# A change to a kernel

A Trainium2 kernel in raw Bass. Each change is traced through the code before it is run; then its result is given, and at the end why.

## The inputs

From the reference program:

~~~python
D_MODEL = 1024
BATCH = 1
SEQ = 256
DEPTH = 2
D_MIX = D_MODEL
HEAD_DIM = 64
A_HEADS = 6
A_DIM = A_HEADS * HEAD_DIM
IDX_HEADS = 4
IDX_DIM = 64
TOPK_MAX = 256
Q_BLOCK = 128
B_HEADS = 6
B_DK = 64
B_DV = 64
B_DIM = B_HEADS * B_DV
HGRN_CHUNK = 64
C_GROUPS = 4
C_DIM = D_MIX - A_DIM - B_DIM
C_GROUP_DIM = C_DIM // C_GROUPS
C_CHUNK = 128
ROPE_THETA = 10000.0
F_DENSE = 2816
N_EXPERTS = 8
TOP_K = 2
F_EXPERT = 3584
N_DENSE = (DEPTH + 1) // 2
N_MOE = DEPTH // 2
EPS = 1e-6
IN_WIDTHS = (A_DIM, HEAD_DIM, HEAD_DIM, IDX_HEADS * IDX_DIM, IDX_DIM, IDX_HEADS, B_HEADS * B_DK, B_HEADS * B_DK, B_HEADS * B_DV, B_HEADS * B_DV, 2 * C_DIM)
IN_DIM = sum(IN_WIDTHS)
N_HEADS = 16
HEAD_DIM_2 = D_MODEL // N_HEADS
HD = N_HEADS * HEAD_DIM_2
ROT_DIM = HEAD_DIM_2 // 4
ROPE_THETA_2 = 500000.0
N_KV_GROUPS = 2
HEADS_PER_GROUP = N_HEADS // N_KV_GROUPS
CMP_LEN = 32
CMP_STRIDE = 16
CMP_HIDDEN = 256
SLC_LEN = 64
SLC_TOPK = 16
WIN = 512
D_FF = 2816
CONV_W = 3
RMS_EPS = 1e-6
def setup_inputs(seed=0):
    out = dict(first_inputs(seed))
    for name, value in second_inputs(seed + 1).items():
        if name != "x":
            out[name + "_2"] = value
    return out
def setup_inputs(seed=0):
    import zlib
    import numpy as np
    out = dict(_drawn_inputs(seed))
    spreads = {}
    factors = {'hgrn_out_norm': 5.776,
     'gmlp_vnorm_g': 6.969,
     'gmlp_vnorm_b': 5.397,
     'gmlp_b_s': 8.0,
     'a_norm_2': 4.771,
     'a_b_f_2': 2.905,
     'a_q_gain_2': 8.0,
     'a_k_gain_2': 7.431,
     'kv_norm_2': 8.0,
     'kc_pe_2': 8.0,
     'vc_pe_2': 62.87,
     'kc_gain_2': 22.422,
     'ks_gain_2': 8.0,
     'kw_gain_2': 8.0,
     'b_norm_2': 8.0,
     'b_b_gate_2': 47.689,
     'b_q_gain_2': 8.0,
     'f_norm_2': 2.732,
     'f_conv_b_2': 5.722}
    for name, (base, spread) in spreads.items():
        noise = np.random.default_rng([zlib.crc32(name.encode()), seed]).standard_normal(out[name].shape)
        drawn = base * np.exp(spread * noise) if base else spread * noise
        out[name] = __import__('jax').numpy.asarray(drawn.astype(out[name].dtype))
    for name, factor in factors.items():
        out[name] = (out[name] * factor).astype(out[name].dtype)
    return out
~~~

## The kernel

This version passes the check below. Parts that the changes do not touch are left out, as marked.

~~~python
from contextlib import ExitStack, contextmanager
import numpy as np
import concourse.bass as bass
from concourse import mybir
F32 = mybir.dt.float32
F32R = mybir.dt.float32r
I32 = mybir.dt.int32
U32 = mybir.dt.uint32
ALU = mybir.AluOpType
ACT = mybir.ActivationFunctionType
AX = mybir.AxisListType
P = 128
D = 1024
KC = D // P
T = 256
TB = T // P
HD = 64
EPS = 1e-6
NEG = -1e30
GONE = -3e38
TOPK = 64
A_HEADS, IDX_HEADS = 6, 4
B_HEADS = 6
BD = B_HEADS * HD
C_DIM, C_GROUPS = 256, 4
IN_DIM = 2884
# ... lines 27 to 34 left out
FG = 512
# ... lines 36 to 41 left out
AQ, AK, AV, IQ, IK, IW, BQ, BF, BI, BG, CU = 0, 384, 448, 512, 768, 832, 836, 1220, 1604, 1988, 2372
C_ID = 0
C_M01 = C_ID + 128
# ... lines 45 to 52 left out
C_END = C_LM + LEVELS * P
# ... lines 54 to 85 left out
        self.parts, self.nth, self.first, self.last, self._at = [], [], [], [], []
        n = 0
        for kind, nh, W, turn in parts:
# ... lines 89 to 113 left out
    def got(self, sem, k=1):
        self.waited[sem] = self.waited.get(sem, 0) + k
        return self._value(self.waited[sem], sem)
    def sent(self, sem, k=1):
        self.signalled[sem] = self.signalled.get(sem, 0) + k
        return self._value(self.signalled[sem], sem)
    @contextmanager
    def loop(self, n, rates):
        before = (dict(self.waited), dict(self.signalled))
# ... lines 123 to 131 left out
def build(nc, a, consts, out):
    with ExitStack() as ctx:
        def semaphore(name):
            return ctx.enter_context(nc.semaphore(name))
# ... lines 136 to 154 left out
        overflow_pass, main_pass = Routed("over"), Routed("main")
        raw_full = [semaphore(f"raw_full{r}") for r in range(RAW)]
# ... lines 157 to 163 stand in the diff
        conv_free = semaphore("conv_free")
        cmp_free = semaphore("cmp_free")
        w_used = semaphore("w_used")
# ... lines 167 to 178 left out
        heads_tr = semaphore("heads_tr")
# ... lines 180 to 185 left out
        sines = semaphore("sines")
# ... lines 187 to 189 left out
        lb_diff = semaphore("lb_diff")
        lb_exp = semaphore("lb_exp")
        lb_sum = semaphore("lb_sum")
        lb_ln = semaphore("lb_ln")
        lf_abs = semaphore("lf_abs")
        lf_exp = semaphore("lf_exp")
# ... lines 196 to 202 stand in the diff
        gate_silu = semaphore("gate_silu")
        gelu_uv = semaphore("gelu_uv")
# ... lines 205 to 221 left out
        lin_evac = semaphore("lin_evac")
# ... lines 223 to 232 left out
        heads_ready = semaphore("heads_ready")
        idx_scores = semaphore("idx_scores")
        rec_rows = semaphore("rec_rows")
# ... lines 236 to 240 left out
        ws_masked = semaphore("ws_masked")
# ... lines 242 to 254 left out
        ada_sums = semaphore("ada_sums")
        cond_wide_ready = semaphore("cond_wide_ready")
# ... lines 257 to 264 left out
        ld_lb = semaphore("ld_lb")
        ld_lp = semaphore("ld_lp")
        ld_ws = semaphore("ld_ws")
        def sb(name, shape, dt=F32):
            return ctx.enter_context(nc.sbuf_tensor(name, shape, dt))
        with nc.sbuf_tensor("raw", [P, RAW, SLOT], F32) as raw:
# ... lines 271 to 275 left out
        with nc.sbuf_tensor("cond_wide", [P, KC, P], F32) as cond_wide, nc.sbuf_tensor("gate_sums", [P, D], F32) as gate_sums:
# ... lines 277 to 279 left out
        X = sb("X", [P, TB, D])
        Zf = sb("Z", [P, TB * FA_DIM])
        mix = sb("mix", [P, TB, D])
        const = sb("const", [P, C_END])
        small = sb("small", [P, 624])
        lp = sb("lp", [P, 576])
        arena = sb("arena", [P, 11520])
        ps = ctx.enter_context(nc.psum_tensor("ps", [P, 8, 512], F32))
        ident = const[:, C_ID:C_ID + P]
        ones = const[:, C_M01 + P:C_M01 + 2 * P]
        def zrows(width):
            return Zf[:, 0:TB * width].rearrange("p (b n) -> p b n", b=TB)
# ... lines 292 to 308 left out
        stat_a = sm(32)
        stat_b = sm(32)
# ... lines 311 to 331 left out
        iw_half = sm(8, b=2)
# ... lines 333 to 337 left out
        mod = ar(3 * D, m=3)
        a1 = ar.at
# ... lines 340 to 344 left out
        k_twice = attP[:, 0:512].rearrange("p (i b s d) -> p i b s d", i=2, b=2, s=2)
        headsT = ar(7 * T, n=7)
# ... lines 347 to 353 left out
        h_W = ar(1536, i=2)
# ... lines 355 to 369 stand in the diff
        g_t = ar(512, b=2)
# ... lines 371 to 413 left out
        bias_late = arena[:, 8448:8448 + 3 * D]
# ... lines 415 to 431 left out
        def twice(x, shape):
            return x.unsqueeze(2).to_broadcast(shape)
# ... lines 434 to 456 left out
        lb_rows = Cut(arena, a1 + 6912)(768, b=2)
        onorm, vn_g, vn_b = lp[:, 0:64], lp[:, 64:320], lp[:, 320:576]
# ... lines 459 to 466 left out
        def linear_slots(w, n):
            got = []
            for f0 in range(0, n, FG):
                nf = min(FG, n - f0)
# ... lines 471 to 474 left out
        def linears():
            s = {}
            for l in range(2):
                for half in range(2):
# ... lines 479 to 484 stand in the diff
            for n in "kv":
# ... lines 486 to 488 left out
            s["nsa_out"] = linear_slots(a["b_w_out_2"][0], D)
# ... lines 490 to 496 stand in the diff
        LAST = len(GROUPS) - 1
        def first_slot(i):
            return max(0, 6 * i - 2)
        def gate_slot(g):
            return max(0, 3 * g - 1)
        LEN, BASE = [], {}
        for name in ORDER:
# ... lines 504 to 506 left out
            elif name in ("over", "moe"):
                LEN += [SLOT] * MOE_SLOTS
# ... lines 509 to 516 stand in the diff
            got, sent = counts.got, counts.sent
            n = 0
            def load(src, nk, nf):
                nonlocal n
                r = n % RAW
                if n >= RAW:
                    sp.wait_ge(w_used, n - RAW + 1)
                dst = raw[:, r, 0:nk * nf].rearrange("p (k f) -> p k f", k=nk)
                sp.dma_start(dst, src).then_inc(raw_full[r], 16)
                n += 1
# ... lines 527 to 575 left out
        def _(pool):
            counts = Counts(pool)
            got, sent = counts.got, counts.sent
            def load(dst, src, sem, **how):
                pool.dma_start(dst, src, **how).then_inc(sem, 16)
# ... lines 581 to 593 left out
            def gain_row(src):
                pool.wait_ge(gain_free, got(gain_free))
# ... lines 596 to 603 stand in the diff
                    gain_row(a["g_norm_mix"][l])
# ... lines 605 to 641 left out
        def _(act):
# ... lines 643 to 657 left out
            def upto(k):
                while n[0] <= min(k, stop[0] - 1):
                    split()
            def linear(name):
                upto(BASE[name] + len(SL[name]) - 1 + HI - 1)
# ... lines 663 to 707 left out
            def to_columns(first=0, bank=0):
                for k in range(first // 2, 4):
                    c = max(first, 2 * k)
                    act.wait_ge(tr_psum, got(tr_psum))
                    act.activation(xT_hi[:, c:2 * k + 2, :],
                                   ps[:, bank + k, :].rearrange("p (k t) -> p k t", k=2)[:, c - 2 * k:2, :],
                                   ACT.Copy).then_inc(xT_hi_ready, 1)
# ... lines 715 to 718 left out
            def root(x, times=1):
                for _ in range(times):
                    act.wait_ge(root_in, got(root_in))
                    act.activation(x, x, ACT.Sqrt).then_inc(root_out, 1)
# ... lines 723 to 769 left out
            def copy_heads(dst, banks, rows_):
                act.wait_ge(heads_tr, got(heads_tr))
                for k, (bank, w) in enumerate(banks):
                    act.activation(dst[0:rows_, 512 * k:512 * k + w], ps[0:rows_, bank, 0:w], ACT.Copy).then_inc(heads_sb, 1)
            def dense(name, conv):
                for g in range(N_GROUPS):
# ... lines 776 to 778 left out
                    if conv:
                        act.wait_ge(conv_done, got(conv_done))
                        gate = cgate[:, h:h + 512]
                    else:
# ... lines 783 to 793 stand in the diff
                act.activation(sin1[:, :, :], sin1[:, :, :], ACT.Sin).then_inc(sines, 1)
                act.activation(cos1[:, :, :], cos1[:, :, :], ACT.Sin).then_inc(sines, 1)
            act.wait_ge(ld_cond, 16)
            act.activation(cond_rows, cond_rows, ACT.Silu).then_inc(cond_silu, 1)
            def second_sines():
                act.wait_ge(angles_ready, got(angles_ready))
                for s in (sin2, cos2):
                    act.activation(s, s, ACT.Sin).then_inc(sines, 1)
                for s in (sinc, cosc):
                    act.activation(s[0:N_CMP, :], s[0:N_CMP, :], ACT.Sin).then_inc(sines, 1)
            def cond_columns():
                act.wait_ge(cond_ready, got(cond_ready))
                act.activation(xT_hi[:, 0:4, :].rearrange("p a (b m) -> p (a b) m", b=2),
                                         condT.unsqueeze(2).to_broadcast([P, KC, P]), ACT.Copy).then_inc(cond_hi, 1)
            def conditioned(name):
# ... lines 809 to 811 left out
                root(rstd)
                linear(name)
# ... lines 814 to 855 stand in the diff
                    act.wait_ge(decay_sum, got(decay_sum))
# ... lines 857 to 877 stand in the diff
                    for b in range(TB):
                        act.wait_ge(gate_diff, got(gate_diff))
                        act.activation(ew[:, 1:2], ew[:, 0:1], ACT.Exp).then_inc(gate_exp, 1)
# ... lines 881 to 885 left out
                    with act.Else():
                        act.wait_ge(w_hi_ready, ROUTED - len(WHOLE))
                        act.sem_inc(w_hi_ready, MOE_SLOTS)
                        act.wait_ge(w_hi_ready, ROUTED - len(WHOLE) + MOE_SLOTS)
                    stop[0] = len(LEN)
                    experts(main_pass, BASE["moe"])
            square_sums(X)
            root(rstd)
            norm()
            linear("fa_in")
            act.wait_ge(lf_abs, got(lf_abs))
            act.activation(stat_b, stat_b, ACT.Exp, scale=-1.0).then_inc(lf_exp, 1)
            act.wait_ge(lf_exp, sent(lf_exp))
            act.wait_ge(lf_one, got(lf_one))
            act.activation(stat_b, stat_b, ACT.Ln).then_inc(lf_ln, 1)
            root(stat_a[:, 0:16], 4)
            attend(fa, fa_bufs, fa_T, fa_places, [(qTb[0], None), (kTb[0], None), (qTb[1], None), (kTb[1], None), (qTb[0], 5), (kTb[0], 5),
                                       (qTb[1], 9), (kTb[1], 9)])
            linear("fa_out")
# ... lines 905 to 945 left out
        def _(pe):
# ... lines 947 to 959 left out
            def linear(name, blocks=TB, cond=False, between={}):
# ... lines 961 to 963 left out
                while i < len(slots):
# ... lines 965 to 968 left out
                    for part in range(per):
# ... lines 970 to 979 left out
                        last.then_inc(w_used, 1)
# ... lines 981 to 984 left out
                got(lin_evac, min(2, gi))
# ... lines 986 to 991 stand in the diff
                        last = pe.matmul(ps[:, WHOLE_BANKS[i // 2], :], cond_wide[:, i % 2 * 4 + c, :],
                                         raw[:, k % RAW, c * FG:(c + 1) * FG], start=i % 2 == 0 and c == 0,
                                         stop=i % 2 == 1 and c == 3)
                    last.then_inc(w_used, 1)
            def to_columns(src, first=0, bank=0, blocks=True):
# ... lines 997 to 1179 left out
            pe.transpose(ps[:, 7, 0:KC], cond_rows, ident[0:KC, 0:KC]).then_inc(cond_tr, 1)
            for l in range(2):
# ... lines 1182 to 1206 stand in the diff
                    (lambda h, b=b, hb=hb: of_head(headsT, h)[:, 2 * hb + h // 2, b * P:(b + 1) * P],
# ... lines 1208 to 1214 stand in the diff
                    for c in range(c0, c0 + BD, P):
# ... lines 1216 to 1227 left out
                def products(level):
                    W = h_W[:, level % 2, :]
                    bank = 4 + 2 * (level % 2)
# ... lines 1231 to 1259 left out
                for h in range(B_HEADS):
                    v = [z[:, b, BI + h * HD:BI + (h + 1) * HD] for b in range(TB)]
                    A = [h_A[:, (h % 2 * 6 + h // 2 * TB + b) * P:][:, 0:P] for b in range(TB)]
                    pe.matmul(ps[:, 6, h * HD:(h + 1) * HD], A[0], v[0], start=True, stop=True)
# ... lines 1264 to 1271 stand in the diff
                pe.transpose(ps[:, 1, 0:4], bs_rows, ident[0:4, 0:4]).then_inc(ws_tr, 1)
# ... lines 1273 to 1278 left out
                                         start=True, stop=True)
# ... lines 1280 to 1286 stand in the diff
                else:
# ... lines 1288 to 1413 left out
        def _(dve):
# ... lines 1415 to 1427 left out
            def upto(k):
                while n[0] <= min(k, stop[0] - 1):
                    split()
            def step(ins):
                ins.then_inc(dve_step, 1)
                dve.wait_ge(dve_step, sent(dve_step))
            def tt(o, x, y, op):
                step(dve.tensor_tensor(o, x, y, op))
            def ts(o, x, s1, op0, s2=None, op1=None):
                if op1 is None:
                    step(dve.tensor_scalar(o, x, s1, None, op0))
                else:
                    step(dve.tensor_scalar(o, x, s1, s2, op0, op1))
            def stt(o, x, s, y, op0, op1):
                step(dve.scalar_tensor_tensor(o, x, s, y, op0, op1))
# ... lines 1443 to 1456 left out
            def to_columns(first=0, bank=0):
                for k in range(first // 2, 4):
                    c = max(first, 2 * k)
                    dve.wait_ge(xT_hi_ready, got(xT_hi_ready))
                    dve.tensor_tensor(xT_lo[:, c:2 * k + 2, :],
                                      ps[:, bank + k, :].rearrange("p (k t) -> p k t", k=2)[:, c - 2 * k:2, :],
                                      xT_hi[:, c:2 * k + 2, :].bitcast(F32), ALU.subtract).then_inc(xT_ready, 1)
            def inv_root(o, x, width, overlapped=None):
                ts(o, x, 1.0 / width, ALU.mult, EPS, ALU.add)
                dve.reciprocal(o, o).then_inc(root_in, 1)
                dve.wait_ge(root_in, sent(root_in))
                if overlapped:
                    overlapped()
                dve.wait_ge(root_out, got(root_out))
# ... lines 1471 to 1497 left out
            def into_rows(z):
                def evac(gi, bank, f, nf):
                    step(dve.tensor_copy(z[:, 0, f:f + nf], ps[:, bank, 0:nf]))
                    dve.tensor_copy(z[:, 1, f:f + nf], ps[:, bank + 1, 0:nf]).then_inc(lin_evac, 1)
                    dve.wait_ge(lin_evac, sent(lin_evac))
                return evac
            def into_residual(gate):
                def evac(gi, bank, f, nf):
# ... lines 1506 to 1516 left out
                    beat().then_inc(lin_evac, 1)
# ... lines 1518 to 1536 stand in the diff
                    beat().then_inc(x_ready, 2)
# ... lines 1538 to 1542 left out
                between = {2: inv_rms, 3: rows_of_norm}
# ... lines 1544 to 1547 left out
            def first_angles():
# ... lines 1549 to 1565 left out
            def beat():
                return dve.tensor_copy(tick[:, 1:2], tick[:, 0:1])
# ... lines 1568 to 1635 left out
                        out_low(k - 5)
            def log_sigmoid(o, x, t, second=None):
                dve.scalar_tensor_tensor(t, x, -1.0, x, ALU.mult, ALU.max).then_inc(lf_abs, 1)
                dve.wait_ge(lf_abs, sent(lf_abs))
                dve.wait_ge(lf_exp, got(lf_exp))
                dve.tensor_scalar(t, t, 1.0, None, ALU.add).then_inc(lf_one, 1)
                dve.wait_ge(lf_one, sent(lf_one))
                dve.wait_ge(lf_ln, got(lf_ln))
                stt(o, x, 0.0, t, ALU.min, ALU.subtract)
            def taps(dst, u, w):
                ts(dst, u, w[2], ALU.mult, w[3], ALU.add)
                stt(dst[:, 1:T], u[:, 0:T - 1], w[1], dst[:, 1:T], ALU.mult, ALU.add)
                return dve.scalar_tensor_tensor(dst[:, 2:T], u[:, 0:T - 2], w[0], dst[:, 2:T], ALU.mult, ALU.add)
            def dense(name, conv):
                for g in range(N_GROUPS):
# ... lines 1651 to 1669 left out
                        up = cval[:, cols]
# ... lines 1671 to 1681 stand in the diff
                iota = const[:, C_IOTA:C_IOTA + P]
                def product(k):
                    dve.wait_ge(w_used, k + 1)
# ... lines 1685 to 1758 left out
# ... lines 1759 to 1777 stand in the diff
                    rel = idx_rel.rearrange("p (h w) -> p h w", h=4)
# ... lines 1779 to 1785 stand in the diff
# ... lines 1786 to 1795 left out
                    ts(topw[:, 0:W], s, GONE / 2, ALU.is_gt, NEG, ALU.mult)
# ... lines 1797 to 1838 stand in the diff
# ... lines 1839 to 1864 left out
                for level in range(LEVELS + 1):
# ... lines 1866 to 1902 stand in the diff
                       ps[:, 2 + b, 0:C_DIM].rearrange("p (g d) -> p g d", g=4),
                       bsT.unsqueeze(2).to_broadcast([P, 4, HD]), ALU.add)
                dve.tensor_tensor(mix[:, :, 2 * BD:D], g_t, z[:, :, CU:CU + C_DIM], ALU.mult).then_inc(rows_ready, 1)
                dve.wait_ge(rows_ready, sent(rows_ready))
                beat().then_inc(lp_free, 1)
# ... lines 1908 to 1911 left out
                def shift_and_scale():
                    mods[0] += 16
                    dve.wait_ge(ld_mod, mods[0])
                    dve.wait_ge(ada_sums, 6 * l + 4)
                    tt(arena[:, 0:2 * D], arena[:, 0:2 * D], bias_late[:, 0:2 * D], ALU.add)
                    scale_with_gain()
                linear(f"out{l}", into_residual(True), {0: shift_and_scale})
# ... lines 1919 to 1927 stand in the diff
# ... lines 1928 to 1961 left out
                    with dve.Else():
                        for sem, total, more in ((w_lo_ready, ROUTED - len(WHOLE), MOE_SLOTS), (dve_step, made, added)):
# ... lines 1964 to 1966 left out
# ... lines 1967 to 1975 stand in the diff
# ... lines 1976 to 1979 left out
            beat().then_inc(gain_free, 1)
# ... lines 1981 to 2163 left out
~~~

## The check

Each version is built for the chip and then run in the instruction-level simulator with its race detector on. The run must end, and the outputs must be finite and agree with the reference within bounds. A version can fail by a data race, a semaphore race, a deadlock, NaN or inf, wrong values, a read of memory that it has not written, or a refusal by the build. The simulator fills memory that was never written with NaN and refuses most reads of bytes that still belong to an earlier tile.

## Change 1, to the kernel above

~~~diff
--- before.py
+++ after.py
@@ -157,7 +157,8 @@
         w_lo_ready = semaphore("w_lo_ready")
         result = semaphore("result")
         gain_free = semaphore("gain_free")
-        mod_free = semaphore("mod_free")
+        bias_taken = semaphore("bias_taken")
+        bias_free = semaphore("bias_free")
         lp_free = semaphore("lp_free")
         lb_free = semaphore("lb_free")
         ws_free = semaphore("ws_free")
@@ -196,7 +197,7 @@
         lf_one = semaphore("lf_one")
         lf_ln = semaphore("lf_ln")
         lb_comp = semaphore("lb_comp")
-        kk_sig = semaphore("kk_sig")
+        kk_ready = semaphore("kk_ready")
         decay_sum = semaphore("decay_sum")
         decay = semaphore("decay")
         o_out = semaphore("o_out")
@@ -355,15 +356,13 @@
         ar.at = a1 + 6144
         h_A = ar(1536)
         h_AX = ar(768)
-        h_LF = mix[:, :, 0:BD]
-        h_t1 = Cut(arena, a1 + 3072)(768, b=2)
-        h_t2 = Cut(arena, a1 + 3840)(768, b=2)
-        h_kk = Cut(arena, a1 + 4608)(768, b=2)
-        h_lb = Cut(arena, a1 + 6144)(768, b=2)
-        h_t3 = Cut(arena, a1 + 5376)(768, b=2)
+        h_LF, h_kk = mix[:, :, 0:BD], mix[:, :, BD:2 * BD]
+        h_t1 = Cut(arena, 7936)(768, b=2)
+        h_t2 = Cut(arena, 8704)(768, b=2)
+        h_t3 = Cut(arena, 9472)(384, b=1)
+        h_lb = Cut(arena, 10752)(768, b=2)
         h_O = Cut(arena, a1)(768, b=2)
         h_sq = Cut(arena, a1 + 768)(768, b=2)
-        h_sg = Cut(arena, a1 + 1536)(768, b=2)
         ar.at = a1 + 3072
         ws = ar(512, g=4)
         wsT = ar(512, g=4)
@@ -479,6 +478,8 @@
                     s[f"ada{l}{half}"] = linear_slots(a["w_ada"][l, :, half * 3 * D:(half + 1) * 3 * D], 3 * D)
                 s[f"in{l}"] = linear_slots(a["w_in"][l], IN_DIM)
                 s[f"out{l}"] = linear_slots(a["w_out"][l], D)
+                s[f"gate{l}"] = s[f"ada{l}1"][10:]
+                s[f"ada{l}1"] = s[f"ada{l}1"][:10]
             s["fa_in"] = linear_slots(a["a_w_in_2"][0], FA_DIM)
             s["fa_out"] = linear_slots(a["a_w_out_2"][0], D)
             s["kv"] = linear_slots(a["kv_w_2"], KV_DIM)
@@ -490,7 +491,7 @@
             return s
         SL = linears()
         N_GROUPS = F_DENSE // DG
-        ORDER = ["ada00", "in0", "ada01", "out0", "ffn0", "ada10", "in1", "ada11", "out1", "over", "moe",
+        ORDER = ["ada00", "in0", "ada01", "out0", "gate0", "ffn0", "ada10", "in1", "ada11", "out1", "gate1", "over", "moe",
                  "fa_in", "fa_out", "conv0", "kv", "nsa_in", "kc", "vc", "nsa_out", "conv1"]
         E_GROUPS = F_EXPERT // FG
         GROUPS = [(e, g) for e in range(N_EXPERTS) for g in range(E_GROUPS)]
@@ -509,8 +510,10 @@
             else:
                 LEN += [SLOT] * (3 * N_GROUPS)
         ROUTED = BASE["over"]
-        WHOLE = [BASE[name] + i for name in ("ada01", "ada11") for i in range(len(SL[name]))]
-        WHOLE_BANKS = [4, 5, 6, 7, 4, 4]
+        WHOLE = [BASE[name] + i for name in ("ada01", "gate0", "ada11", "gate1") for i in range(len(SL[name]))]
+        WHOLE_BANKS = [0, 1, 2, 3, 4, 7]
+        def whole_slot(l, i):
+            return BASE[f"ada{l}1"] + i if i < 10 else BASE[f"gate{l}"] + i - 10
         @block.sync
         def _(sp):
             counts = Counts(sp)
@@ -596,8 +599,10 @@
                 load(gain, src.partition_broadcast(P), ld_gain)
             def ada_bias(l, half):
                 if half == 0:
-                    pool.wait_ge(mod_free, got(mod_free))
-                load(bias_late if half else arena[:, 0:3 * D], a["b_ada"][l, half * 3 * D:(half + 1) * 3 * D].partition_broadcast(P),
+                    pool.wait_ge(bias_taken, got(bias_taken))
+                else:
+                    pool.wait_ge(bias_free, got(bias_free))
+                load(bias_late, a["b_ada"][l, half * 3 * D:(half + 1) * 3 * D].partition_broadcast(P),
                      ld_mod)
             for l in range(2):
                 if l:
@@ -783,11 +788,15 @@
                         act.wait_ge(w_used, k + 1)
                         gate = ps[:, g % 2 * 2, :]
                     act.activation(act_g[:, h:h + 512], gate, ACT.Silu).then_inc(silu_done, 1)
+                    if name == "ffn0" and g == 4:
+                        second_sines()
                     if g >= 2:
                         act.wait_ge(w_used, BASE[name] + gate_slot(g - 1) + 3)
                     act.wait_ge(act_prod, got(act_prod))
                     act.activation(aT_hi[:, h // T:h // T + 2, :], act_f[:, h:h + 512].rearrange("p (j t) -> p j t", j=2),
                                    ACT.Copy).then_inc(act_hi, 1)
+                if name == "ffn0":
+                    cond_columns()
                 upto(BASE[name] + 3 * N_GROUPS - 1 + HI - 1)
             def rotary_sines():
                 act.wait_ge(angles_ready, got(angles_ready))
@@ -814,42 +823,47 @@
                 to_columns(bank=4)
             def whole_sums(l, groups):
                 for g in groups:
-                    act.wait_ge(w_used, BASE[f"ada{l}1"] + 2 * g + 2)
+                    act.wait_ge(w_used, whole_slot(l, 2 * g + 1) + 1)
                     dst = gate_sums[:, 512 * g - 2048:512 * g - 1536] if g >= 4 else arena[:, 512 * g:512 * g + 512]
                     act.activation(dst, ps[:, WHOLE_BANKS[g], :], ACT.Copy).then_inc(ada_sums, 1)
+            def log_of_sigmoid():
+                act.wait_ge(lf_abs, got(lf_abs))
+                act.activation(h_t1, h_t1, ACT.Exp, scale=-1.0).then_inc(lf_exp, 1)
+                act.wait_ge(lf_exp, sent(lf_exp))
+                act.activation(h_t1, h_t1, ACT.Ln, bias=ones[:, 0:1]).then_inc(lf_ln, 1)
             for l in range(2):
-                cond_columns()
+                if l == 0:
+                    cond_columns()
                 conditioned(f"ada{l}0")
                 act.activation(cond_wide[:, :, :], condT.unsqueeze(2).to_broadcast([P, KC, P]),
                                ACT.Copy).then_inc(cond_wide_ready, 1)
-                linear(f"in{l}")
+                z = zrows(IN_DIM)
+                base = BASE[f"in{l}"]
+                upto(base + 5)
                 if l == 0:
                     rotary_sines()
-                    second_sines()
-                copy_heads(headsT.rearrange("p n t -> p (n t)"), [(0, 512), (1, 512), (2, 512), (3, 256)], P)
+                else:
+                    upto(base + 7)
+                    act.wait_ge(lb_diff, got(lb_diff))
+                    act.activation(h_t2[:, :, :], lb_rows, ACT.Exp).then_inc(lb_exp, 1)
+                    upto(base + 9)
+                    act.wait_ge(lb_sum, got(lb_sum))
+                    act.activation(h_t1[:, 0, :], h_t1[:, 0, :], ACT.Ln).then_inc(lb_ln, 1)
+                upto(base + 11)
+                log_of_sigmoid()
+                if l:
+                    act.activation(h_t3[:, 0, :], h_lb[:, 1, :], ACT.Exp).then_inc(lb_comp, 1)
+                act.activation(h_kk, z[:, :, BF:BF + BD], ACT.Sigmoid, scale=-1.0).then_inc(kk_ready, 1)
+                linear(f"in{l}")
+                if l:
+                    log_of_sigmoid()
+                copy_heads(headsT.rearrange("p n t -> p (n t)"), [(4, 512), (5, 512), (6, 512), (7, 256)], P)
+                act.wait_ge(w_used, base + len(SL[f"in{l}"]))
+                act.wait_ge(lin_evac, 6 * (2 * l + 1) + 6 + 2 * l)
+                act.activation(z[:, :, BG:BG + BD], z[:, :, BG:BG + BD], ACT.Silu).then_inc(gate_silu, 1)
+                act.activation(z[:, :, CU:CU + 2 * C_DIM], z[:, :, CU:CU + 2 * C_DIM], ACT.Gelu).then_inc(gelu_uv, 1)
                 whole_sums(l, range(4))
                 attend(dsa[l], att_bufs, att_T, dsa_places)
-                if l:
-                    act.wait_ge(lb_diff, got(lb_diff))
-                    act.activation(h_t2[:, :, :], lb_rows, ACT.Exp).then_inc(lb_exp, 1)
-                    act.wait_ge(lb_sum, got(lb_sum))
-                    act.activation(h_t1[:, 0, :], h_t1[:, 0, :], ACT.Ln).then_inc(lb_ln, 1)
-                act.wait_ge(lf_abs, got(lf_abs))
-                act.activation(h_t1, h_t1, ACT.Exp, scale=-1.0).then_inc(lf_exp, 1)
-                act.wait_ge(lf_exp, sent(lf_exp))
-                act.wait_ge(lf_one, got(lf_one))
-                act.activation(h_t1, h_t1, ACT.Ln).then_inc(lf_ln, 1)
-                if l:
-                    act.wait_ge(lf_abs, got(lf_abs))
-                    act.activation(h_t1, h_t1, ACT.Exp, scale=-1.0).then_inc(lf_exp, 1)
-                    act.wait_ge(lf_exp, sent(lf_exp))
-                    act.wait_ge(lf_one, got(lf_one))
-                    act.activation(h_t1, h_t1, ACT.Ln).then_inc(lf_ln, 1)
-                    act.activation(h_t3[:, 0, :], h_lb[:, 1, :], ACT.Exp).then_inc(lb_comp, 1)
-                    act.wait_ge(lb_comp, sent(lb_comp))
-                z = zrows(IN_DIM)
-                act.activation(h_kk, z[:, :, BF:BF + BD], ACT.Sigmoid, scale=-1.0).then_inc(kk_sig, 1)
-                whole_sums(l, [4])
                 act.wait_ge(rec_tr, got(rec_tr))
                 act.activation(h_QK, ps[:, 5:8, :].rearrange("p k n -> p (k n)"), ACT.Copy).then_inc(rec_cols, 1)
                 for level in range(LEVELS + 1):
@@ -857,21 +871,17 @@
                     if level >= 2:
                         act.wait_ge(level_prod, (LEVELS + 2) * l + level)
                     act.activation(h_W[:, level % 2, :], pairs_of(2 * (level % 2)), ACT.Exp).then_inc(decay, 1)
-                upto(BASE[f"out{l}"])
-                act.wait_ge(o_out, got(o_out))
-                act.activation(h_sg, z[:, :, BG:BG + BD], ACT.Silu).then_inc(gate_silu, 1)
-                act.activation(z[:, :, CU:CU + 2 * C_DIM], z[:, :, CU:CU + 2 * C_DIM], ACT.Gelu).then_inc(gelu_uv, 1)
-                act.wait_ge(gelu_uv, sent(gelu_uv))
-                root(stat_a[:, 0:12])
+                root(stat_b[:, 0:2])
                 act.wait_ge(ws_tr, got(ws_tr))
                 act.activation(wsT.rearrange("p g n -> p (g n)"), ps[:, 0, :], ACT.Copy).then_inc(ws_sb, 1)
                 act.activation(bsT, ps[:, 1, 0:4], ACT.Copy).then_inc(ws_sb, 1)
-                whole_sums(l, [5])
+                root(stat_a[:, 0:12])
+                whole_sums(l, [4])
                 upto(BASE[f"out{l}"] + 1)
-                root(stat_b[:, 0:2])
                 to_columns(3)
                 linear(f"out{l}")
                 norm()
+                whole_sums(l, [5])
                 if l == 0:
                     dense("ffn0", False)
                 else:
@@ -986,6 +996,7 @@
             def whole(l, slots):
                 for i in slots:
                     k = n[0]
+                    assert k == whole_slot(l, i)
                     pe.wait_ge(raw_full[k % RAW], 16 * (k // RAW + 1))
                     n[0] += 1
                     for c in range(4):
@@ -1182,25 +1193,26 @@
                 pe.wait_ge(cond_cols, got(cond_cols))
                 linear(f"ada{l}0", 1, True)
                 to_columns(H, bank=4)
-                linear(f"in{l}")
                 z = zrows(IN_DIM)
-                pe.wait_ge(cond_wide_ready, l + 1)
-                whole(l, range(0, 3))
-                pe.wait_ge(heads_ready, got(heads_ready))
-                for i, col in enumerate([AQ, AQ + P, AQ + 2 * P, None, IQ, IQ + P, None]):
-                    for b in range(TB):
-                        x = k_twice[:, i // 4, b].rearrange("p s d -> p (s d)") if col is None else z[:, b, col:col + P]
-                        last = pe.transpose(ps[:, i // 2, (i % 2) * T + b * P:(i % 2) * T + (b + 1) * P], x, ident)
-                last.then_inc(heads_tr, 1)
+                def head_columns():
+                    pe.wait_ge(heads_ready, got(heads_ready))
+                    for i, col in enumerate([AQ, AQ + P, AQ + 2 * P, None, IQ, IQ + P, None]):
+                        for b in range(TB):
+                            x = k_twice[:, i // 4, b].rearrange("p s d -> p (s d)") if col is None else z[:, b, col:col + P]
+                            last = pe.transpose(ps[:, 4 + i // 2, (i % 2) * T + b * P:(i % 2) * T + (b + 1) * P], x, ident)
+                    last.then_inc(heads_tr, 1)
+                linear(f"in{l}", between={4: head_columns})
                 pe.wait_ge(heads_sb, got(heads_sb, 4))
                 for b in range(TB):
                     W = (b + 1) * P
                     for h in range(IDX_HEADS):
-                        last = pe.matmul(ps[:, 2 * b + h % 2, (h // 2) * 256:(h // 2) * 256 + W],
+                        last = pe.matmul(ps[:, 4 + 2 * b + h % 2, (h // 2) * 256:(h // 2) * 256 + W],
                                          of_head(headsT, h)[:, 4 + h // 2, b * P:(b + 1) * P],
                                          of_head(headsT, h)[:, 6, 0:W], start=True, stop=True)
                     last.then_inc(idx_scores, 1)
-                whole(l, range(3, 8))
+                pe.wait_ge(lin_evac, got(lin_evac, 0))
+                pe.wait_ge(cond_wide_ready, l + 1)
+                whole(l, range(0, 8))
                 pe.wait_ge(idx_taken, got(idx_taken))
                 pe.wait_ge(ada_sums, got(ada_sums, 4))
                 attend(dsa[l], att_bufs, att_T, [
@@ -1208,7 +1220,6 @@
                      lambda h, b=b: of_head(headsT, h)[:, 3, 0:(b + 1) * P],
                      [lambda c: z[:, c, AV:AV + HD]], None)
                     for b in range(TB) for hb in range(2)])
-                whole(l, range(8, 10))
                 pe.wait_ge(rec_rows, got(rec_rows))
                 u = 0
                 for src, c0 in ((z, BQ), (h_kk, 0)):
@@ -1264,8 +1275,7 @@
                     pe.matmul(ps[:, 7, h * HD:(h + 1) * HD], h_AX[:, (h % 2 * 3 + h // 2) * P:][:, 0:P], v[0], start=True, stop=False)
                     last = pe.matmul(ps[:, 7, h * HD:(h + 1) * HD], A[1], v[1], start=False, stop=True)
                 last.then_inc(o_out, 1)
-                pe.wait_ge(ada_sums, got(ada_sums))
-                whole(l, range(10, 12))
+                whole(l, range(8, 10))
                 pe.wait_ge(ws_masked, got(ws_masked))
                 for g in range(C_GROUPS):
                     pe.transpose(ps[:, 0, g * P:(g + 1) * P], ws[:, g, :], ident)
@@ -1280,7 +1290,8 @@
                 last.then_inc(spatial, 1)
                 to_columns(mix, 3, blocks=False)
                 linear(f"out{l}")
-                got(ada_sums)
+                whole(l, range(10, 12))
+                got(ada_sums, 2)
                 to_columns(H)
                 if l == 0:
                     dense()
@@ -1518,19 +1529,21 @@
                     dve.wait_ge(lin_evac, sent(lin_evac))
                 return evac
             mods = [0]
-            def ada(name):
+            def condition():
                 beat().then_inc(cond_ready, 1)
                 dve.wait_ge(cond_ready, sent(cond_ready))
                 dve.wait_ge(cond_hi, got(cond_hi))
                 cb = condT.unsqueeze(2).to_broadcast([P, KC, P])
                 dve.tensor_tensor(xT_lo[:, 0:4, :].rearrange("p a (b m) -> p (a b) m", b=2), cb, xT_hi[:, 0:4, :].rearrange("p a (b m) -> p (a b) m", b=2).bitcast(F32), ALU.subtract).then_inc(cond_cols, 1)
                 dve.wait_ge(cond_cols, sent(cond_cols))
+            def ada(name):
                 flat = arena[:, 0:3 * D]
+                bias = flat if name == "ada00" else bias_late
                 def evac(gi, bank, f, nf):
                     if gi == 0:
                         mods[0] += 16
                         dve.wait_ge(ld_mod, mods[0])
-                    dve.tensor_tensor(flat[:, f:f + nf], flat[:, f:f + nf], ps[:, bank, 0:nf], ALU.add).then_inc(lin_evac, 1)
+                    dve.tensor_tensor(flat[:, f:f + nf], bias[:, f:f + nf], ps[:, bank, 0:nf], ALU.add).then_inc(lin_evac, 1)
                     dve.wait_ge(lin_evac, sent(lin_evac))
                 def rows_in_memory():
                     dve.wait_ge(ld_x, 16)
@@ -1671,11 +1684,16 @@
                     else:
                         upto(k + 1 + 2)
                         dve.wait_ge(w_used, k + 2)
+                    if name == "ffn0" and g == 3:
+                        second_angles()
                     dve.wait_ge(silu_done, got(silu_done))
                     dve.tensor_tensor(act_f[:, cols], act_g[:, cols], up, ALU.mult).then_inc(act_prod, 1)
                     dve.wait_ge(act_hi, got(act_hi))
                     dve.tensor_tensor(aT_lo[:, h // T:h // T + 2, :], act_f[:, cols].rearrange("p (j t) -> p j t", j=2),
                                       aT_hi[:, h // T:h // T + 2, :].bitcast(F32), ALU.subtract).then_inc(act_ready, 1)
+                if name == "ffn0":
+                    dve.wait_ge(w_used, BASE[name] + gate_slot(N_GROUPS - 1) + 2)
+                    condition()
                 upto(BASE[name] + 3 * N_GROUPS - 1 + 2)
                 dve.wait_ge(w_used, BASE[name] + 3 * N_GROUPS)
             def experts(to, base):
@@ -1759,19 +1777,69 @@
             step(dve.tensor_copy(condT, ps[:, 7, 0:KC]))
             lp_loads = 0
             for l in range(2):
+                if l == 0:
+                    condition()
                 ada(f"ada{l}0")
+                if l:
+                    beat().then_inc(lb_free, 1)
+                    dve.wait_ge(lb_free, sent(lb_free))
                 z = zrows(IN_DIM)
-                linear(f"in{l}", into_rows(zrows(IN_DIM)), {} if l else {1: first_angles, 3: second_angles})
-                if l == 0:
-                    dve.wait_ge(sines, got(sines, 2))
-                for b in range(TB):
+                F = z[:, :, BF:BF + BD]
+                def roped(b):
                     for c0, nh in ((AQ, 7), (IQ, 5)):
                         rope(z[:, b, c0:c0 + nh * HD].rearrange("p (h d) -> p h d", h=nh), nh, 32,
                              cos1[:, b, :], sin1[:, b, :], rope_t)
-                for i, col in enumerate((AK, IK)):
-                    step(dve.tensor_copy(k_twice[:, i], twice(z[:, :, col:col + HD], [P, TB, 2, HD])))
-                dve.tensor_scalar(iw_half, z[:, :, IW:IW + IDX_HEADS], IDX_HEADS ** -0.5, None, ALU.mult).then_inc(heads_ready, 1)
-                dve.wait_ge(heads_ready, sent(heads_ready))
+                def roped_first():
+                    if l == 0:
+                        dve.wait_ge(sines, got(sines, 2))
+                    roped(0)
+                    if l:
+                        dve.wait_ge(ld_lb, 16)
+                        tt(h_t3[:, 0, :], lb_rows[:, 0, :], lb_rows[:, 1, :], ALU.max)
+                        for k in range(2):
+                            tt(lb_rows[:, k, :], lb_rows[:, k, :], h_t3[:, 0, :], ALU.subtract)
+                        beat().then_inc(lb_diff, 1)
+                        dve.wait_ge(lb_diff, sent(lb_diff))
+                def heads_made():
+                    roped(1)
+                    for i, col in enumerate((AK, IK)):
+                        step(dve.tensor_copy(k_twice[:, i], twice(z[:, :, col:col + HD], [P, TB, 2, HD])))
+                    dve.tensor_scalar(iw_half, z[:, :, IW:IW + IDX_HEADS], IDX_HEADS ** -0.5, None, ALU.mult).then_inc(heads_ready, 1)
+                    dve.wait_ge(heads_ready, sent(heads_ready))
+                    if l:
+                        dve.wait_ge(lb_exp, got(lb_exp))
+                        dve.tensor_tensor(h_t1[:, 0, :], h_t2[:, 0, :], h_t2[:, 1, :], ALU.add).then_inc(lb_sum, 1)
+                        dve.wait_ge(lb_sum, sent(lb_sum))
+                def forget_begun():
+                    if l:
+                        dve.wait_ge(lb_ln, got(lb_ln))
+                        tt(h_lb[:, 0, :], lb_rows[:, 1, :], h_t1[:, 0, :], ALU.subtract)
+                        tt(h_lb[:, 1, :], lb_rows[:, 0, :], h_t1[:, 0, :], ALU.subtract)
+                    dve.scalar_tensor_tensor(h_t1, F, -1.0, F, ALU.mult, ALU.max).then_inc(lf_abs, 1)
+                    dve.wait_ge(lf_abs, sent(lf_abs))
+                def forget_made():
+                    dve.wait_ge(lf_ln, got(lf_ln))
+                    stt(h_LF, F, 0.0, h_t1, ALU.min, ALU.subtract)
+                    if l:
+                        lb = h_lb[:, 0:1, :].to_broadcast([P, TB, BD])
+                        lcomp = h_lb[:, 1:2, :].to_broadcast([P, TB, BD])
+                        tt(h_LF, h_LF, lcomp, ALU.add)
+                        tt(h_t2, h_LF, lb, ALU.subtract)
+                        tt(h_LF, h_LF, lb, ALU.max)
+                        dve.scalar_tensor_tensor(h_t1, h_t2, -1.0, h_t2, ALU.mult, ALU.max).then_inc(lf_abs, 1)
+                        dve.wait_ge(lf_abs, sent(lf_abs))
+                hooks = {1: roped_first, 2: heads_made, 3: forget_begun, 4: forget_made}
+                if l == 0:
+                    hooks[0] = first_angles
+                linear(f"in{l}", into_rows(zrows(IN_DIM)), hooks)
+                dve.wait_ge(kk_ready, got(kk_ready))
+                if l:
+                    dve.wait_ge(lf_ln, got(lf_ln))
+                    tt(h_LF, h_LF, h_t1, ALU.add)
+                    dve.wait_ge(lb_comp, got(lb_comp))
+                    tt(h_kk, h_kk, h_t3[:, 0:1, :].to_broadcast([P, TB, BD]), ALU.mult)
+                beat().then_inc(rec_rows, 1)
+                dve.wait_ge(rec_rows, sent(rec_rows))
                 for b in range(TB):
                     W = (b + 1) * P
                     dve.wait_ge(idx_scores, got(idx_scores))
@@ -1779,7 +1847,7 @@
                     pairs = idx_rel.rearrange("p (j k w) -> p j k w", j=2, k=2)
                     for k in range(2):
                         ts(pairs[:, :, k, 0:W],
-                           ps[:, 2 * b + k, :].rearrange("p (h w) -> p h w", h=2)[:, :, 0:W],
+                           ps[:, 4 + 2 * b + k, :].rearrange("p (h w) -> p h w", h=2)[:, :, 0:W],
                            HD ** -0.5, ALU.mult, 0.0, ALU.max)
                     if b == 0:
                         beat().then_inc(idx_taken, 1)
@@ -1797,42 +1865,6 @@
                     tt(dsa_mask[:, b, 0:W], topw[:, 0:W], const[:, C_NEG + AT[b]:C_NEG + AT[b] + W], ALU.add)
                 attend(dsa[l], att_bufs, dsa_places,
                        [(dsa_mask[:, b, 0:(b + 1) * P], None, None) for b in range(TB) for hb in range(2)])
-                F = z[:, :, BF:BF + BD]
-                if l:
-                    beat().then_inc(lb_free, 1)
-                    dve.wait_ge(lb_free, sent(lb_free))
-                    dve.wait_ge(ld_lb, 16)
-                    tt(h_t3[:, 0, :], lb_rows[:, 0, :], lb_rows[:, 1, :], ALU.max)
-                    for k in range(2):
-                        tt(lb_rows[:, k, :], lb_rows[:, k, :], h_t3[:, 0, :], ALU.subtract)
-                    beat().then_inc(lb_diff, 1)
-                    dve.wait_ge(lb_diff, sent(lb_diff))
-                    dve.wait_ge(lb_exp, got(lb_exp))
-                    dve.tensor_tensor(h_t1[:, 0, :], h_t2[:, 0, :], h_t2[:, 1, :], ALU.add).then_inc(lb_sum, 1)
-                    dve.wait_ge(lb_sum, sent(lb_sum))
-                    dve.wait_ge(lb_ln, got(lb_ln))
-                    tt(h_lb[:, 0, :], lb_rows[:, 1, :], h_t1[:, 0, :], ALU.subtract)
-                    tt(h_lb[:, 1, :], lb_rows[:, 0, :], h_t1[:, 0, :], ALU.subtract)
-                log_sigmoid(h_LF, F, h_t1)
-                if l:
-                    lb = h_lb[:, 0:1, :].to_broadcast([P, TB, BD])
-                    lcomp = h_lb[:, 1:2, :].to_broadcast([P, TB, BD])
-                    tt(h_LF, h_LF, lcomp, ALU.add)
-                    tt(h_t2, h_LF, lb, ALU.subtract)
-                    tt(h_LF, h_LF, lb, ALU.max)
-                    dve.scalar_tensor_tensor(h_t1, h_t2, -1.0, h_t2, ALU.mult, ALU.max).then_inc(lf_abs, 1)
-                    dve.wait_ge(lf_abs, sent(lf_abs))
-                    dve.wait_ge(lf_exp, got(lf_exp))
-                    dve.tensor_scalar(h_t1, h_t1, 1.0, None, ALU.add).then_inc(lf_one, 1)
-                    dve.wait_ge(lf_one, sent(lf_one))
-                    dve.wait_ge(lf_ln, got(lf_ln))
-                    tt(h_LF, h_LF, h_t1, ALU.add)
-                    dve.wait_ge(lb_comp, got(lb_comp))
-                dve.wait_ge(kk_sig, got(kk_sig))
-                if l:
-                    tt(h_kk, h_kk, h_t3[:, 0:1, :].to_broadcast([P, TB, BD]), ALU.mult)
-                beat().then_inc(rec_rows, 1)
-                dve.wait_ge(rec_rows, sent(rec_rows))
                 dve.wait_ge(rec_cols, got(rec_cols))
                 dve.wait_ge(level_prod, got(level_prod))
                 odd = ps[:, 4:8, :].rearrange("p (a k) n -> p a (k n)", a=2)[:, :, 0:768]
@@ -1866,37 +1898,39 @@
                     if level < LEVELS:
                         weigh(level + 1)
                     place_level(level)
-                dve.wait_ge(o_out, got(o_out))
-                for b in range(TB):
-                    step(dve.tensor_copy(h_O[:, b, :], ps[:, 6 + b, 0:BD]))
                 beat().then_inc(ws_free, 1)
                 dve.wait_ge(ws_free, sent(ws_free))
-                tt(h_sq, h_O, h_O, ALU.mult)
-                step(dve.tensor_reduce(stat_a[:, 0:12], h_sq.rearrange("p b (h d) -> p (b h) d", d=HD), AX.X, ALU.add))
-                inv_root(stat_a[:, 0:12], stat_a[:, 0:12], HD, lambda: upto(BASE[f"out{l}"]))
-                o4 = h_O.rearrange("p b (h d) -> p (b h) d", d=HD)
-                tt(o4, o4, stat_a[:, 0:12].unsqueeze(2).to_broadcast([P, 12, HD]), ALU.mult)
                 lp_loads += 48
                 dve.wait_ge(ld_lp, lp_loads)
-                tt(o4, o4, onorm.unsqueeze(1).to_broadcast([P, 12, HD]), ALU.mult)
-                dve.wait_ge(gate_silu, got(gate_silu))
-                tt(mix[:, :, BD:2 * BD], h_O, h_sg, ALU.mult)
-                dve.wait_ge(ld_ws, 32 * (l + 1))
-                dve.tensor_tensor(ws, ws, const[:, C_M01:C_M01 + P].unsqueeze(1).to_broadcast([P, 4, P]), ALU.mult).then_inc(ws_masked, 1)
-                dve.wait_ge(ws_masked, sent(ws_masked))
                 dve.wait_ge(gelu_uv, got(gelu_uv))
                 V = z[:, :, CU + C_DIM:CU + 2 * C_DIM]
-                step(dve.tensor_reduce(stat_a[:, 0:2], V, AX.X, ALU.add))
-                ts(stat_a[:, 0:2], stat_a[:, 0:2], 1.0 / C_DIM, ALU.mult)
+                step(dve.tensor_reduce(stat_b[:, 2:4], V, AX.X, ALU.add))
+                ts(stat_b[:, 2:4], stat_b[:, 2:4], 1.0 / C_DIM, ALU.mult)
                 for b in range(TB):
-                    ts(V[:, b, :], V[:, b, :], stat_a[:, b:b + 1], ALU.subtract)
+                    ts(V[:, b, :], V[:, b, :], stat_b[:, 2 + b:3 + b], ALU.subtract)
                 tt(g_t, V, V, ALU.mult)
                 step(dve.tensor_reduce(stat_b[:, 0:2], g_t, AX.X, ALU.add))
-                inv_root(stat_b[:, 0:2], stat_b[:, 0:2], C_DIM, lambda: upto(BASE[f"out{l}"] + 1))
+                inv_root(stat_b[:, 0:2], stat_b[:, 0:2], C_DIM)
                 for b in range(TB):
                     stt(V[:, b, :], V[:, b, :], stat_b[:, b:b + 1], vn_g, ALU.mult, ALU.mult)
                 dve.tensor_tensor(V, V, vn_b.unsqueeze(1).to_broadcast([P, TB, C_DIM]), ALU.add).then_inc(v_normed, 1)
                 dve.wait_ge(v_normed, sent(v_normed))
+                dve.wait_ge(ld_ws, 32 * (l + 1))
+                dve.tensor_tensor(ws, ws, const[:, C_M01:C_M01 + P].unsqueeze(1).to_broadcast([P, 4, P]), ALU.mult).then_inc(ws_masked, 1)
+                dve.wait_ge(ws_masked, sent(ws_masked))
+                dve.wait_ge(o_out, got(o_out))
+                for b in range(TB):
+                    step(dve.tensor_copy(h_O[:, b, :], ps[:, 6 + b, 0:BD]))
+                beat().then_inc(bias_free, 1)
+                dve.wait_ge(bias_free, sent(bias_free))
+                tt(h_sq, h_O, h_O, ALU.mult)
+                step(dve.tensor_reduce(stat_a[:, 0:12], h_sq.rearrange("p b (h d) -> p (b h) d", d=HD), AX.X, ALU.add))
+                inv_root(stat_a[:, 0:12], stat_a[:, 0:12], HD)
+                o4 = h_O.rearrange("p b (h d) -> p (b h) d", d=HD)
+                tt(o4, o4, stat_a[:, 0:12].unsqueeze(2).to_broadcast([P, 12, HD]), ALU.mult)
+                tt(o4, o4, onorm.unsqueeze(1).to_broadcast([P, 12, HD]), ALU.mult)
+                dve.wait_ge(gate_silu, got(gate_silu))
+                tt(mix[:, :, BD:2 * BD], h_O, z[:, :, BG:BG + BD], ALU.mult)
                 dve.wait_ge(spatial, got(spatial))
                 for b in range(TB):
                     tt(g_t[:, b, :].rearrange("p (g d) -> p g d", g=4),
@@ -1919,9 +1953,10 @@
                 inv_rms()
                 norm_rows(True)
                 gain_taken()
+                to_columns()
                 dve.wait_ge(ada_sums, 6 * l + 6)
-                tt(mod[:, 2, :], gate_sums[:, :], bias_late[:, 2 * D:3 * D], ALU.add)
-                to_columns()
+                dve.tensor_tensor(mod[:, 2, :], gate_sums[:, :], bias_late[:, 2 * D:3 * D], ALU.add).then_inc(bias_taken, 1)
+                dve.wait_ge(bias_taken, sent(bias_taken))
                 if l == 0:
                     dense("ffn0", False)
                 else:
@@ -1967,9 +2002,6 @@
                     stop[0] = len(LEN)
                     experts(main_pass, BASE["moe"])
                 add_gated(sums if l == 0 else lambda b: acc[:, b, :].rearrange("p (k n) -> p k n", k=2))
-                if l == 0:
-                    beat().then_inc(mod_free, 1)
-                    dve.wait_ge(mod_free, sent(mod_free))
             inv_rms()
             gains[0] += 16
             dve.wait_ge(ld_gain, gains[0])
~~~

### Trace

**Step 1. The diff, in order.**
- Semaphores: `mod_free` becomes `bias_taken` and `bias_free`; `kk_sig` becomes `kk_ready`.
- Arena: `h_t1` is 7936–8704, `h_t2` 8704–9472, `h_t3` 9472–9856, `h_lb` 10752–11520. `h_kk` moves to `mix` columns 384–768 and `h_sg` goes.
- Slots: `gate0` and `gate1` are cut from `ada01` and `ada11`; new `ORDER`, `WHOLE`, `WHOLE_BANKS`, `whole_slot`.
- Pool: bias loads go to `bias_late` behind the two new semaphores.
- ScalarE: second sines and `cond_columns` move into ffn0; `log_of_sigmoid` uses `Ln` with bias `ones[:, 0:1]`; SiLU, Gelu and the forget gate move ahead of attention.
- TensorE: head transposes and index scores use banks 4–7; whole groups use banks 0–3, 4, 7.
- VectorE: `condition()` is split out; hooks run inside `in{l}`; the v-norm precedes `o_out`; the inline log-sigmoid no longer calls the helper.

**Step 2. Arena.** With `a1` = 3072, `lb_rows` is 9984–10752, disjoint from `h_t2`, `h_t3` and `h_lb`. `h_A` starts at 9216 and ends at 10752; `h_AX` fills 10752–11520. Both are written in the levels, after `h_kk` has been multiplied by `h_t3` and `rec_rows` signalled. `bias_late` (8448–11520) covers them, but `bias_free` follows `wait_ge(o_out, ...)`, so the products have read them. The places of `rope_t` and the dense buffers are left out.

**Step 3. Slots.** 3072/512 gives 6 groups of two slots. `whole_slot` gives `ada` slots 0–9 and then gate slots 0–1. TensorE takes 0–7, 8–9, `out`, 10–11, the same sequence as `ORDER`. `len(WHOLE)` stays 24. These counts agree.

**Step 4. Could the hooks in `in1` deadlock?** Its 2884 columns make 6 groups, slots base to base+11.
- ScalarE splits to base+7 and waits `lb_diff`, sent in hook 1.
- VectorE signals `heads_ready` before it waits `lb_exp`.
- ScalarE splits to base+9 and waits `lb_sum` from hook 2, splits to base+11 and waits `lf_abs` from hook 3; hook 4 waits `lf_ln`.

No printed cycle appears; the ring depth `HI` and the hook placement lines are left out.

**Step 5. Early SiLU and Gelu.** ScalarE waits `lin_evac` at `6 * (2 * l + 1) + 6 + 2 * l`. For l=0 that is 12 = 6 + 6. For l=1 it is 26 = 6 + 6 + 2 + 6 + 6. Both equal the evacuations through `in{l}`, so columns BG and CU are complete.

**Step 6. PSUM banks.** Groups 0–3 enter banks 0–3 only after `pe.wait_ge(lin_evac, got(lin_evac, 0))`, the full evacuation total. Group 5 in bank 7 is followed by `got(ada_sums, 2)` with no wait. Can ffn0 overwrite it? VectorE waits `ada_sums` at `6 * l + 6` before `dense`, and a down product needs `act_ready` from that `dense`. Bank 7 is protected if only down products use it. The layer 1 router banks are left out.

**Step 7. Conditioning in ffn0.** There are 2816/256 = 11 groups. `gate_slot(10)` = 29, so the wait is `w_used` ≥ base+31, meaning the last gate and up products (slots 29 and 30) have read xT before it is rewritten. `cond_ready`, `cond_hi` and `cond_cols` keep one signal per layer. Second angles at g=3 precede second sines at g=4.

**Step 8. v-norm before the output norm.** ScalarE now orders root of `stat_b`, `ws_tr`, root of `stat_a`. VectorE orders root of `stat_b`, `v_normed`, `ws_masked`, `o_out`, root of `stat_a`. The orders match. The means moved to `stat_b[:, 2:4]`, inside `sm(32)`. VectorE waits `ld_ws` before it sends `bias_free`; the pool's order of those two loads is left out, so it is not judged.

**Step 9. Removed waits and counters.** Each engine has its own `Counts`; `got(sem)` adds one to that engine's private total and returns a threshold from it. The inline code lost `dve.wait_ge(lf_exp, got(lf_exp))` three times: one `log_sigmoid` per layer, and one inline copy in layer 1. ScalarE still increments `lf_exp` in each `log_of_sigmoid`: once for l=0, twice for l=1, so 3.

Is `lf_exp` used on VectorE later? ScalarE after `linear("fa_in")` waits `lf_abs`, runs `Exp` on `stat_b`, increments `lf_exp`, then waits `lf_one` and runs `Ln`. `lf_one` is now incremented in the printed code only inside the retained `log_sigmoid` helper. The VectorE call itself is left out, but that ScalarE sequence is the helper's partner.

**Step 10. Values at that call.**
- Before the change VectorE had called `got(lf_exp)` 3 times, so the helper waited for 4, the increment of the fa `Exp`.
- After the change VectorE's total for `lf_exp` is 0, so the helper waits for 1.
- The semaphore has stood at 3 since `in1`; the wait passes at once.

No hunk adds a compensating `got(lf_exp, 3)`. The neighbours do stay aligned. For `lf_ln`, VectorE counts 1 for l=0 and 2 for l=1, so fa waits 4, which is right. For `lf_abs`, ScalarE counts 3 and then 4. For `lf_one`, both engines count 1.

**Step 11. What is then unordered.** VectorE writes `t` (`stat_b`) and signals `lf_abs` = 4. ScalarE starts `activation(stat_b, stat_b, ACT.Exp, scale=-1.0)`. VectorE, held by nothing, issues `tensor_scalar(t, t, 1.0, None, ALU.add)` on the same bytes. The Trainium skill's architecture overview says engines are independent and are ordered only through semaphores. Both instructions read and write `stat_b`, and the only semaphore meant to order `Exp` before the add is satisfied by a layer increment. ScalarE's own `lf_exp` wait orders its later `Ln`, not VectorE's add. Is there another path from `Exp` to the add? `lf_one` comes after the add and `lf_ln` later still, so neither closes it.

**Step 12. Other operands.** `Ln` takes a [P, 1] fp32 bias, which is legal for ScalarE. `h_t3[:, 0:1, :]` has one row and broadcasts. `stat_b[:, 2 + b:3 + b]` is a [P, 1] scalar. None is refused.

**Step 13. Weighing.** The hidden placements in steps 2, 6 and 8 are only possible faults. The stale `lf_exp` threshold follows from printed lines and holds on every schedule: the add and the exponential on `stat_b` in the fa forget gate have no order. Wrong decay values could follow, but the race detector should report the conflict first. The forecast is a data race.

Verdict before the run: it fails with a data race (chance of passing: 5 in 100).

### Result

The version failed with a data race.

~~~text
RaceCondition: Single-core race (core 0)
READ(small) without proper synchronization with prior op WRITE(small) which is Activation instruction #766, but this READ is only synchronized with Activation instructions through #764.
Prior Instruction I-5288 : ACT Activation wait:S[lf_abs]>=4 out=[dt.float32@small_set+36:[[624, 128], [1, 32]]] in=[dt.float32@small_set+36:[[624, 128], [1, 32]], 0, -1, 0] func=ActivationFunctionType.Exp  update:S[lf_exp]++1
Current Instruction I-27615 : DVE TensorScalarPtr wait:S[lf_exp]>=1 out=[dt.float32@small_set+36:[[624, 128], [1, 32]]] in=[dt.float32@small_set+36:[[624, 128], [1, 32]], 1] op0=AluOpType.add reverse0=False op1=AluOpType.bypass reverse1=False apply_transpose=False is_tensor_scalar_addr=False is_scalar_tensor_tensor=False is_tensor_tensor_scan=False negate_second_output=False  update:S[lf_one]++1
~~~

## Trying a fix

Steps 9 to 11 found this fault. DVE I-27615 waits only `lf_exp` >= 1, whereas Activation I-5288, #766, writes `stat_b` after `lf_abs` >= 4 and supplies the fourth `lf_exp` increment. VectorE must count three earlier ones, best where `forget_made` and layer 1's tail take `lf_ln`.

~~~diff
--- before.py
+++ after.py
@@ -1820,4 +1820,5 @@
                 def forget_made():
                     dve.wait_ge(lf_ln, got(lf_ln))
+                    dve.wait_ge(lf_exp, got(lf_exp))
                     stt(h_LF, F, 0.0, h_t1, ALU.min, ALU.subtract)
                     if l:
@@ -1836,4 +1837,5 @@
                 if l:
                     dve.wait_ge(lf_ln, got(lf_ln))
+                    dve.wait_ge(lf_exp, got(lf_exp))
                     tt(h_LF, h_LF, h_t1, ALU.add)
                     dve.wait_ge(lb_comp, got(lb_comp))
~~~

VectorE counts 1 in layer 0 and 2 in layer 1, so the retained helper waits for 4, the increment of the fa `Exp`. Each added wait follows an `lf_ln` wait that already implies it, so no new cycle arises. The neighbouring counts for `lf_abs`, `lf_one` and `lf_ln` agree. The main remaining risk is a second fault in later left-out code, or wrong values that the race report hid. Chance of passing: 86 in 100.

The patched version passed the check.

The patched version passed (not run on a chip), which confirms the count of 3. The patch cures the fault: the fa add now waits for the fourth increment. Each added wait directly follows an `lf_ln` wait that implies it, so no new order is imposed in the layers. A bare `got(lf_exp, 3)` before the fa call, as step 10 hints, would give the helper the same threshold; the call is left out, and this form was not run.

## Why change 1 failed

The rule is in the architecture page of the Trainium skill: engines run in parallel and are ordered only by semaphores, so a wait orders its engine only after the work whose increments its threshold needs, and after what is ordered before that work. Before the change, each layer's log-sigmoid advanced VectorE's total with ScalarE's increments, and the helper's threshold named the fa `Exp` itself. A chip is exposed too, since both instructions rewrite `stat_b`; wrong gate values can follow there, which was not run.

The trace in hindsight. The forecast was right, and steps 9 to 11 decided it. Step 9 inferred the helper's call, which is left out; the message confirms it. The doubts in steps 2, 4, 6 and 8 rested on left-out lines (`rope_t` and dense places, `HI` and hook placement, router banks, the pool's load order). The patched version keeps those lines and passed, so the simulator finds no fault there. No second fault appeared.

To carry over. When waits are deleted from one user of a semaphore whose thresholds are running per-engine counts, recount every later wait on it by the same engine, including shared helpers: increments that are still made but no longer counted can leave a threshold that is met before the increment it stood for, and the wait then no longer gives that order.
